# A change to a kernel

A Trainium2 kernel in Tile for eight cores. Each change is traced through the code before it is run; then its result is given, and at the end why.

## The inputs

From the reference program:

~~~python
D_MODEL = 1024
BATCH = 1
SEQ = 1024
DEPTH = 2
N_MIXERS = 2
RMS_EPS = 1e-6
LN_EPS = 1e-5
GMLP_EXPAND = 2
GMLP_WIDTH = GMLP_EXPAND * D_MODEL
GMLP_CHUNK = 128
GMLP_GROUPS = 8
GMLP_GROUP_WIDTH = GMLP_WIDTH // GMLP_GROUPS
HEAD_DIM = 64
HEADS_PER_GROUP = D_MODEL // HEAD_DIM
DILATED_GROUPS = ((128, 1), (512, 4), (2048, 16))
N_DIL_GROUPS = len(DILATED_GROUPS)
ATTN_WIDTH = HEADS_PER_GROUP * HEAD_DIM
ATTN_BLOCK = 128
ROPE_THETA = 10000.0
N_A_LAYERS = (DEPTH + 1) // 2
N_B_LAYERS = DEPTH // 2
kernel_name = "hybrid_gmlp_dilated_attn_trunk"
_drawn_inputs = setup_float32
def setup_float32(seed: int = 0) -> dict:
    key = jax.random.key(0)
    ks = jax.random.split(key, 12)
    D = D_MODEL
    x = jax.random.normal(ks[0], (BATCH, SEQ, D), jnp.float32)
    norm_pre = 1.0 + 0.05 * jax.random.normal(ks[1], (DEPTH, D), jnp.float32)
    norm_post = 1.0 + 0.05 * jax.random.normal(ks[2], (DEPTH, D), jnp.float32)
    a_w_in = jax.random.normal(ks[3], (N_A_LAYERS, D, 3 * GMLP_WIDTH), jnp.float32) * D ** -0.5
    a_ln_g = 1.0 + 0.05 * jax.random.normal(ks[4], (N_A_LAYERS, GMLP_WIDTH), jnp.float32)
    a_ln_b = 0.02 * jax.random.normal(ks[5], (N_A_LAYERS, GMLP_WIDTH), jnp.float32)
    a_w_s = jax.random.normal(ks[6], (N_A_LAYERS, GMLP_GROUPS, GMLP_CHUNK, GMLP_CHUNK), jnp.float32) * GMLP_CHUNK ** -0.5
    a_b_s = 1.0 + 0.1 * jax.random.normal(ks[7], (N_A_LAYERS, GMLP_GROUPS, GMLP_CHUNK), jnp.float32)
    a_w_out = jax.random.normal(ks[8], (N_A_LAYERS, GMLP_WIDTH, D), jnp.float32) * GMLP_WIDTH ** -0.5
    b_w_in = jax.random.normal(ks[9], (N_B_LAYERS, D, N_DIL_GROUPS * 3 * ATTN_WIDTH + ATTN_WIDTH), jnp.float32) * D ** -0.5
    b_w_out = jax.random.normal(ks[10], (N_B_LAYERS, ATTN_WIDTH, D), jnp.float32) * ATTN_WIDTH ** -0.5
    return {"x": x, "norm_pre": norm_pre, "norm_post": norm_post,
            "a_w_in": a_w_in, "a_ln_g": a_ln_g, "a_ln_b": a_ln_b, "a_w_s": a_w_s,
            "a_b_s": a_b_s, "a_w_out": a_w_out, "b_w_in": b_w_in, "b_w_out": b_w_out}
def setup_float32(seed=0):
    import zlib
    import numpy as np
    out = dict(_drawn_inputs(seed))
    spreads = {}
    factors = {'a_ln_b': 5.168}
    for name, (base, spread) in spreads.items():
        noise = np.random.default_rng([zlib.crc32(name.encode()), seed]).standard_normal(out[name].shape)
        drawn = base * np.exp(spread * noise) if base else spread * noise
        out[name] = __import__('jax').numpy.asarray(drawn.astype(out[name].dtype))
    for name, factor in factors.items():
        out[name] = (out[name] * factor).astype(out[name].dtype)
    return out
def setup_inputs():
    return {k: jnp.asarray(v).astype(jnp.bfloat16) for k, v in setup_float32(0).items()}
~~~

## The kernel

This version passes the check below.

~~~python
import numpy as np
import ml_dtypes
import concourse.bass as bass
from concourse import mybir
from concourse.replica_groups import get_cc_xor_peer_info
BF = mybir.dt.bfloat16
F32 = mybir.dt.float32
I32 = mybir.dt.int32
AF = mybir.ActivationFunctionType
OP = mybir.AluOpType
GROUPS = [list(range(8))]
D = 1024
S = 1024
BIG = 1e30
NEGINF = -3e38
LANES = 3
def input_shard_spec():
    m = ("core_a", "core_b", "hbm")
    return {
        "a_ln_g": (None, m),
        "a_ln_b": (None, m),
        "a_w_s": (None, m, None, None),
        "a_b_s": (None, m, None),
    }
def _tables():
    bf = ml_dtypes.bfloat16
    inv = (1.0 / (np.float32(10000.0) ** (np.arange(0, 64, 2, dtype=np.float32) / np.float32(64)))).astype(np.float32)
    ang = np.arange(S, dtype=np.float32)[:, None] * inv[None, :]
    cos = np.tile(np.cos(ang).T, (4, 1))
    sin = np.tile(np.sin(ang).T, (4, 1))
    rot = np.zeros((128, 128), np.float32)
    for h in range(2):
        for i in range(32):
            rot[h * 64 + 32 + i, h * 64 + i] = -1.0
            rot[h * 64 + i, h * 64 + 32 + i] = 1.0
    i = np.arange(128)[:, None]
    j = np.arange(128)[None, :]
    add = lambda ok: np.where(ok, 0.0, -BIG)
    cur, prev = j <= i, j >= i
    res = i % 4 == j % 4
    m01 = np.concatenate([add(prev), add(cur)], 1)
    m2 = np.concatenate([add(res), add(res & cur)], 1)
    small = np.concatenate([np.eye(128, dtype=np.float32), rot], 1).astype(bf)
    big = np.concatenate([cos, sin, m01, m2], 1).astype(bf)
    to_dil = (np.arange(32)[None, :] == i // 4).astype(np.float32)
    to_tok = (np.arange(131)[None, :] - 3 == 4 * (i % 32)).astype(np.float32)
    four = np.arange(4)[None, :]
    small = np.concatenate([small, to_tok.astype(bf)], 1)
    pair = np.concatenate([i % 64 == j % 64, to_dil, i % 4 == four, i // 32 == four, i % 32 == j % 32], 1).astype(np.float32)
    return small, big, pair
def kernel(tc, ins, outs):
    nc = tc.nc
    out = outs[0]
    x = ins["x"]
    PE, ACT, DVE, POOL, SP = nc.tensor, nc.scalar, nc.vector, nc.gpsimd, nc.sync
    small_np, big_np, pair_np = _tables()
    smalld = nc.inline_tensor(small_np, name="ktabs")
    bigd = nc.inline_tensor(big_np, name="ktabb")
    paird = nc.inline_tensor(pair_np, name="ktabp")
    pid = nc.sync.partition_id()
    with tc.sbuf_pool(name="per", bufs=1) as per, tc.sbuf_pool(name="rot2", bufs=2) as r2, tc.psum_pool(name="ps", bufs=1) as psp:
        def bank(shape=(128, 512), dt=F32, tag="ps", nm="bk"):
            return psp.tile(list(shape), dt, name=nm, tag=tag, bufs=6 if tag == "ps" else 2)
        small = per.tile([128, small_np.shape[1]], BF, name="small")
        big = per.tile([128, big_np.shape[1]], BF, name="big")
        ptab = per.tile([128, pair_np.shape[1]], F32, name="ptab")
        pair, to_dil, is_res, is_blk, quad = (ptab[:, a:b] for a, b in ((0, 128), (128, 160), (160, 164), (164, 168), (168, 296)))
        ident, rot, to_tok = small[:, 0:128], small[:, 128:256], small[:, 256:387]
        cos, sin = big[:, 0:1024], big[:, 1024:2048]
        m01, m2 = big[:, 2048:2304], big[:, 2304:2560]
        wout = per.tile([128, 16, D], BF, name="wout")
        bw = per.tile([128, 8, 10, 128], BF, name="bw")
        bwo = per.tile([128, 8, D], BF, name="bwo")
        mhalf = per.tile([128, 8], F32, name="mhalf")
        POOL.memset(mhalf[:], -0.5)
        ones = per.tile([128, 128], BF, name="ones")
        POOL.memset(ones[:], 1.0)
        wide = per.tile([128, 512], BF, name="wide")
        POOL.memset(wide[:], 0.0)
        gP = per.tile([128, 512], BF, name="gP")
        gQ = per.tile([128, 512], BF, name="gQ")
        gF = per.tile([128, 512], BF, name="gF")
        gF4 = per.tile([128, 256], BF, name="gF4")
        x1q = [per.tile([128, 256], F32, name=f"x1q{q}") for q in range(2)]
        xo = [per.tile([128, 512], BF, name=f"xo{h}") for h in range(2)]
        xq = [per.tile([128, 512], BF, name=f"xq{h}") for h in range(2)]
        x1 = [per.tile([128, 512], F32, name=f"x1{h}") for h in range(2)]
        s4 = [per.tile([128, 4], F32, name=f"s4{h}") for h in range(2)]
        h2T = [per.tile([128, 8, 8, 64], BF, name="h2T0"), per.tile([128, 8, 2, 8, 32], BF, name="h2T1")]
        st = per.tile([128, 8, 6], F32, name="st")
        stall = [per.tile([128, 8, 4, 6], F32, name=f"stall{h}") for h in range(2)]
        yR = [per.tile([128, 8, 2, 64], BF, name=f"yR{h}") for h in range(2)]
        h2s = [per.tile([128, 2, 4, 64], BF, name=f"h2s{h}") for h in range(2)]
        def rsqrt(pool, a, n, nm):
            y = pool.tile([128, n], F32, name="rq" + nm)
            POOL.tensor_tensor(y[:], a[:], mhalf[:, 0:n], OP.pow)
            return y
        class Exchange:
            def __init__(self, dst, pieces=1):
                self.dst = dst
                self.cm = tc.collective(replica_groups=GROUPS, shared_outs=[dst], sems=pieces)
                self.cc = self.cm.__enter__()
            def send(self, d_ap, s_ap, **kw):
                inc = self.cc.remote_dma_broadcast_einops(d_ap, s_ap, remote_sem=self.cc.sems[0], **kw)
                self.cc.wait_inc(self.cc.sems[0], inc, acquire=[self.dst])
                self.cm.__exit__(None, None, None)
            def send_pieces(self, d_aps, s_aps, **kw):
                incs = [self.cc.remote_dma_broadcast_einops(d, s, remote_sem=sem, **kw) for d, s, sem in zip(d_aps, s_aps, self.cc.sems)]
                for d, inc, sem in zip(d_aps, incs, self.cc.sems):
                    self.cc.wait_inc(sem, inc, acquire=[d])
                self.cm.__exit__(None, None, None)
        ms_cm = tc.manual_schedule(engines={mybir.EngineType.PE, mybir.EngineType.Activation, mybir.EngineType.DVE, mybir.EngineType.Pool})
        ms_cm.__enter__()
        pa_cm = tc.sbuf_pool(name="pa", bufs=1)
        pa = pa_cm.__enter__()
        pa2_cm = tc.sbuf_pool(name="pa2", bufs=2)
        pa2 = pa2_cm.__enter__()
        xn = pa.tile([128, 8, D], BF, name="xn")
        yA = [pa.tile([128, 8, 2, 64], BF, name=f"yA{h}") for h in range(2)]
        wv = pa.tile([128, 8, 256], BF, name="wv")
        wu = pa.tile([128, 8, 256], BF, name="wu")
        wz = pa.tile([128, 8, 256], BF, name="wz")
        g0 = pa.tile([128, 8], BF, name="g0")
        g0f = pa.tile([128, 8], F32, name="g0f")
        win = ins["a_w_in"]
        loads = []
        def load(dst, src):
            return SP.dma_start(dst, src)
        def big_load(dst, src):
            i = load(dst, src)
            if len(loads) >= LANES:
                tc.add_manual_dep(i.ins, loads[-LANES].ins.name, mybir.DependencyInfo(mybir.DependencyClass.Sync, mybir.DependencyReason.DATA), reason="few loads in flight")
            loads.append(i)
        def loadx(c):
            load(xn[:, c, :], x[0, c * 128:(c + 1) * 128, :])
        def loadw(t, off):
            load(t[:], win[0, :, bass.ds(pid * 256 + off, 256)].rearrange("(k p) n -> p k n", p=128))
        wsn = pa.tile([128, 128], BF, name="wsn")
        lng = pa.tile([128, 2], BF, name="lng")
        lnb = pa.tile([128, 2], BF, name="lnb")
        bsB = pa.tile([128, 128], BF, name="bsB")
        def halves(n):
            return slice(n * 64, n * 64 + 64), slice(n * 512, n * 512 + 512)
        smalls = []
        smalls.append(lambda: load(ptab[:], paird[:, :]))
        for n in range(2):
            ps_, cs = halves(n)
            smalls.append(lambda ps_=ps_, cs=cs: load(xo[0][ps_, :], x[0, bass.ds(pid * 64, 64), cs]))
            smalls.append(lambda ps_=ps_, cs=cs: load(gQ[ps_, :], ins["norm_pre"][1:2, cs].partition_broadcast(64)))
            smalls.append(lambda ps_=ps_, cs=cs: load(gP[ps_, :], ins["norm_post"][0:1, cs].partition_broadcast(64)))
        for n in range(2):
            ps_, cs = halves(n)
            for q in range(2):
                smalls.append(lambda n=n, q=q, cs=cs: load(xo[1][n * 64 + q * 32:n * 64 + q * 32 + 32, :], x[0, bass.ds(pid * 32 + 512 + 256 * q, 32), cs]))
            smalls.append(lambda ps_=ps_, cs=cs: load(gF[ps_, :], ins["norm_post"][1:2, cs].partition_broadcast(64)))
        with nc.allow_non_contiguous_dma(reason="small per-channel vectors"):
            loadx(0)
            load(small[:], smalld[:, :])
            loadx(1)
            load(g0[:], ins["norm_pre"][0, :].rearrange("(k p) -> p k", p=128))
            loadx(2)
            loadw(wv, 2048)
            loadx(3)
            loadx(4)
            loadw(wz, 4096)
            loadx(5)
            loadx(6)
            loadx(7)
            load(wsn[:], ins["a_w_s"][0, 0, :, :])
            load(lng[:], ins["a_ln_g"][0, :].rearrange("(c p) -> p c", p=128))
            load(lnb[:], ins["a_ln_b"][0, :].rearrange("(c p) -> p c", p=128))
            loadw(wu, 0)
            load(bsB[:], ins["a_b_s"][0, 0:1, :].partition_broadcast(128))
        wo3 = ins["a_w_out"][0].rearrange("(k p) n -> p k n", p=128)
        for k in range(16):
            big_load(wout[:, k, :], wo3[:, k, :])
            if k % 2:
                smalls.pop(0)()
        bwin = ins["b_w_in"][0]
        JS = [0, 1, 3, 4, 6, 7, 2, 5, 8, 9]
        for j, src in enumerate(JS):
            for k in range(0, 8, 4):
                big_load(bw[:, k:k + 4, j, :], bwin[k * 128:k * 128 + 512, bass.ds(pid * 128 + src * 1024, 128)].rearrange("(k p) n -> p k n", p=128))
            if smalls:
                smalls.pop(0)()
            if j == 1:
                big_load(big[:, 0:1024], bigd[:, 0:1024])
                big_load(big[:, 1024:2048], bigd[:, 1024:2048])
            if j == 3:
                load(big[:, 2048:2560], bigd[:, 2048:2560])
        while smalls:
            smalls.pop(0)()
        for c in range(4):
            load(gF4[c * 32:c * 32 + 32, :], ins["norm_post"][1:2, c * 256:c * 256 + 256].partition_broadcast(32))
        bo3 = ins["b_w_out"][0].rearrange("(k p) n -> p k n", p=128)
        for k in range(8):
            big_load(bwo[:, k, :], bo3[:, k, :])
        hT = pa.tile([128, 8, S], BF, name="hT")
        vsb = pa.tile([128, 8, 256], BF, name="vsb")
        vh = pa.tile([128, 8, 256], BF, name="vh")
        DVE.tensor_copy(g0f[:], g0[:])
        def fold(t, ks, eng):
            for k in ks:
                if eng is ACT:
                    ACT.activation(t[:, k, :], t[:, k, :], AF.Copy, scale=g0f[:, k:k + 1])
                else:
                    DVE.tensor_scalar(t[:, k, :], t[:, k, :], g0f[:, k:k + 1], None, OP.mult)
        rs_of = {}
        def sq_x(c, eng):
            junk = pa2.tile([128, D], BF, name="junk")
            ss = pa2.tile([128, 1], F32, name="ss", bufs=4)
            rs = pa2.tile([128, 1], F32, name="rs", bufs=4)
            if eng is ACT:
                ACT.activation(junk[:], xn[:, c, :], AF.Square, accum_out=ss[:])
            else:
                DVE.scalar_tensor_tensor(junk[:], xn[:, c, :], 1.0, xn[:, c, :], OP.mult, OP.mult, accum_out=ss[:])
            POOL.tensor_scalar(rs[:], ss[:], 1.0 / D, 1e-6, OP.mult, OP.add)
            POOL.tensor_tensor(rs[:], rs[:], mhalf[:, 0:1], OP.pow)
            rs_of[c] = rs
        tps = {}
        def scale_x(c):
            DVE.tensor_scalar(xn[:, c, :], xn[:, c, :], rs_of[c][:], None, OP.mult)
        def tr_x(c):
            tps[c] = bank((128, 8, 128), BF, nm="tp")
            for k in range(8):
                PE.transpose(tps[c][:, k, :], xn[:, c, k * 128:(k + 1) * 128], ident)
        def evac_x(c, eng):
            (DVE.tensor_copy if eng is DVE else ACT.copy)(hT[:, :, c * 128:(c + 1) * 128], tps[c][:])
        def vpart(c):
            vp = bank((128, 256))
            for k in range(8):
                PE.matmul(vp[:], hT[:, k, c * 128:(c + 1) * 128], wv[:, k, :], start=(k == 0), stop=(k == 7))
            ACT.activation(vsb[:, c, :], vp[:], AF.Gelu)
        def bn(c):
            DVE.bn_stats(st[:, c, :], vsb[:, c, :])
        def stats_send(ex, h):
            ex.send(stall[h][:].rearrange("p r c s -> p r (c s)"), st[:, 4 * h:4 * h + 4, :].rearrange("p c s -> p (c s)"), repeat="R p f -> S p R f")
        def proj_A(w, h, ct, mid=()):
            p = bank()
            for k in range(8):
                if k == 4:
                    for f in mid:
                        f()
                PE.matmul(p[:], w[:, k, ct * 128:(ct + 1) * 128], hT[:, k, h * 512:h * 512 + 512], start=(k == 0), stop=(k == 7))
            return p
        def zpart(h, ct, later=None):
            zp = proj_A(wz, h, ct)
            zt = pa2.tile([128, 512], BF, name="zt")
            ACT.activation(zt[:], zp[:], AF.Tanh, scale=0.5)
            zz = pa2.tile([128, 512], BF, name=f"zz{ct}")
            f = lambda: DVE.scalar_tensor_tensor(zz[:], zt[:], 1.0, zp[:], OP.add, OP.mult)
            f() if later is None else later.append(f)
            return zz
        vn = {}
        def vnorm_stats(h):
            mv = pa2.tile([128, 4, 2], F32, name="mv")
            for c in range(4):
                DVE.bn_aggr(mv[:, c, :], stall[h][:, :, c, :])
            ve = pa2.tile([128, 4], F32, name="ve")
            DVE.tensor_scalar(ve[:], mv[:, :, 1], 1e-5, None, OP.add)
            vn[h] = mv, rsqrt(pa2, ve, 4, "v")
        def vnorm(h):
            mv, rsv = vn[h]
            nmr = pa2.tile([128, 4], F32, name="nmr")
            def one(c):
                DVE.tensor_scalar(vh[:, 4 * h + c, :], vsb[:, 4 * h + c, :], rsv[:, c:c + 1], nmr[:, c:c + 1], OP.mult, OP.add)
            return [lambda: DVE.scalar_tensor_tensor(nmr[:], mv[:, :, 0], -1.0, rsv[:], OP.mult, OP.mult)] + [lambda c=c: one(c) for c in range(4)]
        def spatial(h, ct, zz):
            sp = bank((128, 4, 128))
            for c in range(4):
                PE.matmul(sp[:, c, :], vh[:, 4 * h + c, ct * 128:(ct + 1) * 128], wsT[:], start=True, stop=True)
            sv = pa2.tile([128, 4, 128], BF, name="sv")
            DVE.scalar_tensor_tensor(sv[:], sp[:], hg[:, ct:ct + 1], t2[:, ct:ct + 1, :].to_broadcast([128, 4, 128]), OP.mult, OP.add)
            svz = pa2.tile([128, 512], BF, name=f"svz{ct}")
            DVE.tensor_tensor(svz[:], sv[:].rearrange("p c t -> p (c t)"), zz[:], OP.mult)
            return svz
        ugs = {}
        def upart(h, ct, svz, mid=()):
            up = proj_A(wu, h, ct, mid)
            ug = pa2.tile([128, 512], BF, name="ug")
            ACT.activation(ug[:], up[:], AF.Gelu)
            ugs[h, ct] = ug
            if svz is not None:
                umul(h, ct, svz)
        def umul(h, ct, svz):
            ug = ugs[h, ct]
            if h == 0:
                DVE.tensor_tensor(yA[h][:, :, ct, :], ug[:].rearrange("p (s t) -> p s t", s=8), svz[:].rearrange("p (s t) -> p s t", s=8), OP.mult)
            else:
                a, b = (t[:].rearrange("p (q s t) -> p s q t", q=2, s=8) for t in (ug, svz))
                DVE.tensor_tensor(yA[h][:, :, ct, :].rearrange("p s (q t) -> p s q t", q=2), a, b, OP.mult)
        def out_proj(h, mid=()):
            y2 = bank(tag="oz", nm="y2")
            for kk in range(16):
                if kk == 5:
                    for f in mid:
                        f()
                for n in range(2):
                    PE.matmul(y2[n * 64:n * 64 + 64, :], yR[h][:, kk // 2, kk % 2, :], wout[:, kk, n * 512:(n + 1) * 512], start=(kk == 0), stop=(kk == 15))
            return y2
        def mid_norm(h, mid=(), fill=()):
            y2 = out_proj(h, mid)
            s3 = s4[h]
            yp = r2.tile([128, 512], BF, name="yp")
            DVE.tensor_tensor(yp[:], y2[:], gP[:], OP.mult)
            junkb = r2.tile([128, 512], BF, name="junk5")
            ACT.activation(junkb[:], yp[:], AF.Square, accum_out=s3[:, 2:3])
            junk = r2.tile([128, 512], BF, name="junk5")
            ACT.activation(junk[:], y2[:], AF.Square, accum_out=s3[:, 0:1])
            junkc = r2.tile([128, 512], BF, name="junk6")
            DVE.scalar_tensor_tensor(junkc[:], yp[:], 2.0, xo[h][:], OP.mult, OP.mult, accum_out=s3[:, 1:2])
            if h == 1:
                ex_h2[1] = Exchange(h2T[1][:], 2)
            yield
            pp = bank((128, 4), tag="oz", nm="pp")
            PE.matmul(pp[:], pair, s3[:], start=True, stop=True)
            c3 = r2.tile([128, 4], F32, name="c3")
            a = r2.tile([128, 1], F32, name="a0")
            DVE.tensor_scalar(a[:], pp[:, 0:1], 1.0 / D, 1e-6, OP.mult, OP.add)
            DVE.tensor_scalar(c3[:], pp[:], 1.0 / D, None, OP.mult)
            sx = r2.tile([128, 1], F32, name="sx")
            DVE.tensor_scalar(sx[:], pp[:, 3:4], 1.0 / D, 1e-6, OP.mult, OP.add)
            rs = rsqrt(r2, a, 1, "m")
            yq = r2.tile([128, 512], BF, name="yq")
            DVE.tensor_tensor(yq[:], yp[:], gQ[:], OP.mult)
            for _ in range(2):
                fill and fill.pop(0)()
            t = r2.tile([128, 1], F32, name="tm")
            DVE.tensor_scalar(t[:], c3[:, 2:3], rs[:], c3[:, 1:2], OP.mult, OP.add)
            v = r2.tile([128, 1], F32, name="vm")
            DVE.tensor_scalar(v[:], t[:], rs[:], sx[:], OP.mult, OP.add)
            rs2 = rsqrt(r2, v, 1, "n")
            for _ in range(2):
                fill and fill.pop(0)()
            r12 = r2.tile([128, 1], F32, name="r12")
            DVE.tensor_tensor(r12[:], rs[:], rs2[:], OP.mult)
            d1 = r2.tile([128, 128], BF, name="d1")
            d2 = r2.tile([128, 128], BF, name="d2")
            DVE.tensor_scalar(d2[:], ident, rs2[:], None, OP.mult)
            DVE.tensor_scalar(d1[:], ident, r12[:], None, OP.mult)
            yield
            tph = bank((128, 4, 2, 64), tag="oz", nm="tph")
            for dj in range(4):
                PE.matmul(tph[:, dj, :, :].rearrange("p n t -> p (n t)"), xq[h][:, dj * 128:dj * 128 + 128], d2[:], start=True, stop=False)
                PE.matmul(tph[:, dj, :, :].rearrange("p n t -> p (n t)"), yq[:, dj * 128:dj * 128 + 128], d1[:], start=False, stop=True)
            ACT.copy(h2s[h][:].rearrange("p n d t -> p d n t"), tph[:])
            if h == 0:
                ex_h2[h].send_pieces([h2T[h][:, 4 * n:4 * n + 4] for n in range(2)], [h2s[h][:, n] for n in range(2)], repeat="R p k t -> S p k R t")
            else:
                ex_h2[h].send_pieces([h2T[h][:, 4 * n:4 * n + 4] for n in range(2)], [h2s[h][:, n].rearrange("p k (q t) -> p k q t", q=2) for n in range(2)], repeat="R p k q t -> S p k q R t")
            while fill:
                fill.pop(0)()
            DVE.scalar_tensor_tensor(x1[h][:], yp[:], rs[:], xo[h][:], OP.mult, OP.add)
            if h == 1:
                for q in range(2):
                    for c in range(4):
                        r0 = c // 2 * 64 + q * 32
                        SP.dma_start(x1q[q][c * 32:c * 32 + 32, :], x1[1][r0:r0 + 32, c % 2 * 256:c % 2 * 256 + 256])
            yield
        def a2a(ex, h):
            ex.send(yR[h][:].rearrange("p r c t -> p r (c t)"), yA[h][:].rearrange("p r c t -> p r (c t)"), rearrange="R P S F -> S P R F")
        ex_h2 = {}
        wsm = pa.tile([128, 128], BF, name="wsm")
        wsT = pa.tile([128, 128], BF, name="wsT")
        hbs = pa.tile([128, 128], F32, name="hbs")
        hg = pa.tile([128, 2], F32, name="hg")
        hb = pa.tile([128, 2], F32, name="hb")
        t2 = pa.tile([128, 2, 128], F32, name="t2")
        def spatial_weight():
            wsTp = bank((128, 128), BF, nm="wsTp")
            PE.transpose(wsTp[:], wsm[:], ident)
            DVE.tensor_copy(wsT[:], wsTp[:])
            DVE.tensor_scalar(hbs[:], bsB[:], 0.5, None, OP.mult)
            DVE.tensor_scalar(hg[:], lng[:], 0.5, None, OP.mult)
            DVE.tensor_scalar(hb[:], lnb[:], 0.5, None, OP.mult)
        def spatial_bias():
            rsp = bank((128, 128))
            PE.matmul(rsp[:], ones[:], wsT[:], start=True, stop=True)
            for ct in range(2):
                DVE.scalar_tensor_tensor(t2[:, ct, :], rsp[:], hb[:, ct:ct + 1], hbs[:], OP.mult, OP.add)
        def own_tokens(h):
            DVE.tensor_tensor(xq[h][:], xo[h][:], gQ[:], OP.mult)
            junk = r2.tile([128, 512], BF, name="junk5")
            ACT.activation(junk[:], xo[h][:], AF.Square, accum_out=s4[h][:, 3:4])
        warm = pa.tile([128, 1], F32, name="warm")
        ACT.activation(warm[:], mhalf[:, 0:1], AF.Gelu)
        ex = Exchange(stall[0][:])
        scratch = bank(nm="scratch")
        for _ in range(9):
            PE.matmul(scratch[:], ones[:], wide[:], start=True, stop=True)
        sq_x(0, ACT)
        sq_x(1, ACT)
        scale_x(0)
        tr_x(0)
        scale_x(1)
        DVE.tensor_copy(g0f[:], g0[:])
        sq_x(2, ACT)
        tr_x(1)
        evac_x(0, DVE)
        fold(wv, range(0, 5), DVE)
        fold(wv, range(5, 8), ACT)
        sq_x(3, ACT)
        scale_x(2)
        sq_x(4, ACT)
        vpart(0)
        evac_x(1, DVE)
        tr_x(2)
        vpart(1)
        sq_x(5, ACT)
        evac_x(2, DVE)
        scale_x(3)
        tr_x(3)
        bn(0)
        vpart(2)
        sq_x(6, ACT)
        evac_x(3, DVE)
        scale_x(4)
        tr_x(4)
        bn(1)
        sq_x(7, ACT)
        vpart(3)
        scale_x(5)
        tr_x(5)
        POOL.affine_select(wsm[:], wsn[:], [[-1, 128]], OP.is_ge, 0.0, base=0, channel_multiplier=1)
        fold(wz, range(0, 8), DVE)
        bn(2)
        bn(3)
        stats_send(ex, 0)
        evac_x(4, DVE)
        fold(wu, range(0, 4), ACT)
        scale_x(6)
        zz0 = zpart(0, 0, zf0 := [])
        tr_x(6)
        evac_x(5, DVE)
        scale_x(7)
        fold(wu, range(4, 8), ACT)
        spatial_weight()
        ex = Exchange(yR[0][:])
        zz1 = zpart(0, 1, zf0)
        evac_x(6, ACT)
        vnorm_stats(0)
        spatial_bias()
        tr_x(7)
        upart(0, 0, None)
        for f in vnorm(0):
            f()
        zf0.pop(0)()
        svs = [spatial(0, 0, zz0)]
        zf0.pop(0)()
        svs.append(spatial(0, 1, zz1))
        umul(0, 0, svs[0])
        upart(0, 1, svs[1])
        a2a(ex, 0)
        vpart(4)
        evac_x(7, DVE)
        bn(4)
        vpart(5)
        bn(5)
        vpart(6)
        bn(6)
        vpart(7)
        bn(7)
        ex = Exchange(stall[1][:])
        stats_send(ex, 1)
        own_tokens(0)
        m0 = mid_norm(0, (), fill := [])
        ex_h2[0] = Exchange(h2T[0][:], 2)
        vnorm_stats(1)
        next(m0)
        z10 = zpart(1, 0, zf := [])
        fill[:0] = vnorm(1) + zf
        next(m0)
        z11 = zpart(1, 1, zf)
        fill.append(zf[1])
        upart(1, 0, None, [lambda: next(m0)])
        svs = [spatial(1, 0, z10), spatial(1, 1, z11)]
        umul(1, 0, svs[0])
        upart(1, 1, svs[1])
        ex = Exchange(yR[1][:])
        a2a(ex, 1)
        pa2_cm.__exit__(None, None, None)
        pa_cm.__exit__(None, None, None)
        with tc.sbuf_pool(name="pb", bufs=1, reuse_waits="tile") as pb, tc.sbuf_pool(name="pb2", bufs=2, reuse_waits="tile") as pb2:
            qk = {(g, w): pb.tile([128, S], BF, name=f"qk{g}{w}") for g in range(3) for w in range(2)}
            V0 = pb.tile([128, 8, 128], BF, name="V0")
            V12 = pb.tile([128, 8, 2, 128], BF, name="V12")
            zzb = [pb.tile([128, 512], BF, name=f"zzb{h}") for h in range(2)]
            yB = [pb.tile([128, 512], BF, name=f"yB{h}") for h in range(2)]
            yR2 = pb.tile([128, 8, 64], BF, name="yRb")
            yRq = pb.tile([128, 2, 8, 32], BF, name="yRq")
            xf = wout[:, 0:4, :].rearrange("p a (b f) -> p (a b) f", b=2)
            xfq = wout[:, 4:8, :].rearrange("p a (b f) -> p (a b) f", b=4).rearrange("p (q r) f -> p q r f", q=2)
            def hk(h, k):
                return h2T[h][:, k].rearrange("p r t -> p (r t)") if h == 0 else h2T[h][:, k].rearrange("p q r t -> p (q r t)")
            def perm(ap):
                return ap.rearrange("p (i r) -> p r i", r=4)
            roped = {}
            def P(hf, g, w, *mid):
                p = bank()
                for k in range(8):
                    if k == 6:
                        for f in mid:
                            f()
                    PE.matmul(p[:], bw[:, k, g * 2 + w, :], hk(hf, k), start=(k == 0), stop=(k == 7))
                raw = pb2.tile([128, 512], BF, name="raw")
                ACT.copy(raw[:], p[:])
                ra = pb2.tile([128, 512], BF, name="ra")
                rb = pb2.tile([128, 512], BF, name="rb")
                ts_ = slice(hf * 512, hf * 512 + 512)
                DVE.tensor_tensor(rb[:], raw[:], sin[:, ts_], OP.mult)
                while rests:
                    rests.pop(0)()
                exps()
                (DVE if hf == 0 else POOL).tensor_tensor(ra[:], raw[:], cos[:, ts_], OP.mult)
                roped[hf, g, w] = ra, rb
            def R(hf, g, w):
                ra, rb = roped[hf, g, w]
                rp = bank()
                PE.matmul(rp[:], rot, rb[:], start=True, stop=True)
                if g == 0:
                    DVE.tensor_tensor(qk[g, w][:, hf * 512:hf * 512 + 512], rp[:], ra[:], OP.add)
                else:
                    dv = qk[g, w][:].rearrange("p (r n i) -> p r n i", r=4, n=2)[:, :, hf, :]
                    DVE.tensor_tensor(dv, perm(rp[:]), perm(ra[:]), OP.add)
            def qblocks(hf, g):
                if g == 0:
                    return [(b - 4 * hf, b, b > 0) for b in range(4 * hf, 4 * hf + 4)]
                return [(r, 2 * r + hf, hf == 1) for r in range(4)]
            def scores(hf, g, e, mx, zs, split):
                q, kx = qk[g, 0], qk[g, 1]
                mk = m2 if g == 2 else m01
                blks = qblocks(hf, g)[e:e + 2]
                tl = [bank(nm="s0"), bank(nm="s1")]
                for i, (li, qb, hp) in enumerate(blks):
                    k0, nn = (qb * 128 - 128, 256) if hp else (qb * 128, 128)
                    for h in range(2):
                        hs = slice(h * 64, h * 64 + 64)
                        PE.matmul(tl[h][:, i * 256:i * 256 + nn], q[hs, qb * 128:qb * 128 + 128], kx[hs, k0:k0 + nn], start=(i == 0), stop=True, skip_group_check=True)
                sc = {}
                nm = pb2.tile([128, 2, 2], F32, name="nm", bufs=3)
                def maxima(i):
                    li, qb, hp = blks[i]
                    nn = 256 if hp else 128
                    for h in range(2):
                        sc[h, li] = pb2.tile([128, 256], F32, name="sc", bufs=8)
                        DVE.tensor_tensor_reduce(sc[h, li][:, 0:nn], tl[h][:, i * 256:i * 256 + nn], mk[:, 256 - nn:256], 1.0, NEGINF, OP.add, OP.max, accum_out=mx[:, h * 4 + li:h * 4 + li + 1])
                def rest():
                    maxima(1)
                    DVE.tensor_scalar(nm[:], mx.rearrange("p (h b) -> p h b", h=2)[:, :, e:e + 2], -0.125, None, OP.mult)
                maxima(0)
                if split:
                    rests.append(rest)
                else:
                    rest()
                def one(h, li, nn):
                    pt = pb2.tile([128, 256], BF, name="pt", bufs=26) if nn == 256 else pb2.tile([128, 128], BF, name="ps", bufs=18)
                    ACT.activation(pt[:, 0:nn], sc[h, li][:, 0:nn], AF.Exp, bias=nm[:, h, li - e:li - e + 1], scale=0.125, accum_out=zs[:, h * 4 + li:h * 4 + li + 1])
                    pts[hf, g, h, li] = pt
                for li, qb, hp in blks:
                    for h in range(2):
                        pend.append(lambda h=h, li=li, nn=256 if hp else 128: one(h, li, nn))
            pend = []
            rests = []
            def exps(n=4):
                while pend and n:
                    pend.pop(0)()
                    n -= 1
            pts = {}
            def to_dilated(S0, MZ):
                ex_ = pb2.tile([128, 4, 4, 4], F32, name="exd")
                DVE.tensor_tensor(ex_[:], S0[:].rearrange("p (c b) -> p b c", b=4).unsqueeze(3).to_broadcast([128, 4, 4, 4]),
                                  is_res.unsqueeze(1).unsqueeze(1).to_broadcast([128, 4, 4, 4]), OP.mult)
                def move():
                    bm = bank((128, 16), nm="bm")
                    for b in range(4):
                        PE.matmul(bm[32 * b:32 * b + 32, :], to_dil, ex_[:, b, :, :].rearrange("p c r -> p (c r)"), start=True, stop=True, tile_position=(0, 32 * b))
                    DVE.tensor_copy(MZ[:, :, 0, :], bm[:].rearrange("p (s x) -> p s x", s=2))
                return move
            def weights(MZ):
                M = pb2.tile([128, 8], F32, name="Mj")
                DVE.tensor_reduce(M[:], MZ[:, 0, :, :].rearrange("p g x -> p x g"), mybir.AxisListType.X, OP.max)
                d = pb2.tile([128, 3, 8], F32, name="dj")
                DVE.tensor_tensor(d[:], MZ[:, 0, :, :], M[:].unsqueeze(1).to_broadcast([128, 3, 8]), OP.subtract)
                e = pb2.tile([128, 3, 8], F32, name="ej")
                exps(2)
                ACT.activation(e[:], d[:], AF.Exp, scale=0.125)
                exps()
                yield
                w = pb2.tile([128, 3, 8], F32, name="wj")
                DVE.tensor_tensor(w[:], e[:], MZ[:, 1, :, :], OP.mult)
                zt = pb2.tile([128, 8], F32, name="zj")
                DVE.tensor_reduce(zt[:], w[:].rearrange("p g x -> p x g"), mybir.AxisListType.X, OP.add)
                DVE.reciprocal(zt[:], zt[:])
                a = pb2.tile([128, 3, 8], F32, name="aj")
                DVE.scalar_tensor_tensor(a[:], e[:], 0.5, zt[:].unsqueeze(1).to_broadcast([128, 3, 8]), OP.mult, OP.mult)
                yield a
            def to_tokens(a):
                ex_ = pb2.tile([128, 4, 4, 2], BF, name="ext")
                DVE.tensor_tensor(ex_[:], a[:, 0, :].rearrange("p (h r) -> p r h", h=2).unsqueeze(2).to_broadcast([128, 4, 4, 2]),
                                  is_blk.unsqueeze(1).unsqueeze(3).to_broadcast([128, 4, 4, 2]), OP.mult)
                def move():
                    bm = bank((128, 8), nm="bm")
                    for r in range(4):
                        PE.matmul(bm[:], to_tok[:, 3 - r:131 - r], ex_[:, r, :, :].rearrange("p b h -> p (b h)"), start=(r == 0), stop=(r == 3))
                    a0 = pb2.tile([128, 4, 2], F32, name="a0t")
                    DVE.tensor_copy(a0[:].rearrange("p b h -> p (b h)"), bm[:])
                    return a0
                return move
            def diagonals(hf, g, ag, eng=DVE):
                dg = {}
                for li, qb, hp in qblocks(hf, g):
                    for h in range(2):
                        dg[li, h] = pb2.tile([128, 128], BF, name="dg", bufs=24)
                        (DVE if li == 3 else eng).tensor_scalar(dg[li, h][:], ident, ag(h, li), None, OP.mult)
                return dg
            def weighted_banks(hf, g, dg):
                units = [(li, qb, kb, 128 * (hp and kb == qb)) for li, qb, hp in qblocks(hf, g) for kb in ((qb - 1, qb) if hp else (qb,))]
                for u0 in range(0, len(units), 2):
                    us = units[u0:u0 + 2]
                    tp = bank((128, 2, 2, 128), nm="tw")
                    for u, (li, qb, kb, off) in enumerate(us):
                        for h in range(2):
                            PE.matmul(tp[:, u, h, :], pts[hf, g, h, li][:, off:off + 128], dg[li, h][:], start=True, stop=True, skip_group_check=True)
                    n = len(us)
                    pw = pb2.tile([128, 2, 2, 128], BF, name="pw", bufs=12)
                    turn[0] += 1
                    (ACT.copy if turn[0] % 3 else DVE.tensor_copy)(pw[:, 0:n], tp[:, 0:n])
                    yield g, pw, us
            turn = [0]
            def add_values(O, bk, started, q=None):
                g, pw, us = bk
                for u, (li, qb, kb, off) in enumerate(us):
                    for h in range(2):
                        hs = slice(h * 64, h * 64 + 64)
                        lv = V0[:, kb, hs] if g == 0 else V12[:, kb, g - 1, hs]
                        if g == 0:
                            c = li if q is None else li % 2
                            dst, p = O[hs, c * 128:c * 128 + 128], pw[:, u, h, :]
                        elif q is None:
                            dst, p = perm(O[hs, :])[:, li, :], pw[:, u, h, :]
                        else:
                            dst, p = perm(O[hs, 0:256])[:, li, :], pw[:, u, h, q * 64:q * 64 + 64]
                        PE.matmul(dst, lv, p, start=h not in started, stop=True, skip_group_check=True)
                        started.add(h)
            def v0proj(hf, *mid):
                vp = bank((128, 512))
                for b in range(4):
                    if b == 3 - hf:
                        for f in mid:
                            f()
                    for k in range(8):
                        PE.matmul(vp[:, b * 128:b * 128 + 128], hk(hf, k)[:, b * 128:b * 128 + 128], bw[:, k, 6, :], start=(k == 0 and b == 0), stop=(k == 7), skip_group_check=True)
                return lambda eng: eng(V0[:, 4 * hf:4 * hf + 4, :].rearrange("p b n -> p (b n)"), vp[:])
            def v12proj(hf, r0):
                vp = bank((128, 2, 256))
                for e in range(2):
                    for k in range(8):
                        PE.matmul(vp[:, e, :], hk(hf, k)[:, r0 + e::4], bw[:, k, 7:9, :].rearrange("p j n -> p (j n)"), start=(k == 0 and e == 0), stop=(k == 7), skip_group_check=True)
                vdst = V12[:].rearrange("p (r n) g k -> p r n (g k)", n=2)[:, r0:r0 + 2, hf, :]
                return lambda eng: eng(vdst, vp[:])
            def zproj(hf):
                p = bank(nm="zb")
                for k in range(8):
                    PE.matmul(p[:], bw[:, k, 9, :], hk(hf, k), start=(k == 0), stop=(k == 7))
                zt = pb2.tile([128, 512], BF, name="ztb", bufs=1)
                yield
                ACT.activation(zt[:], p[:], AF.Tanh, scale=0.5)
                yield
                DVE.scalar_tensor_tensor(zzb[hf][:], zt[:], 1.0, p[:], OP.add, OP.mult)
                yield
            def gather0(ex, srcs):
                cc = ex.cc
                for arm in tc.SwitchCoreId([mybir.EngineType.Pool], n=128):
                    r = arm.logical % 8
                    to = get_cc_xor_peer_info(arm.logical, r)
                    for q in range(2):
                        cc.remote_dma(xfq[:, q, r, :], srcs[q][:], remote_sem=cc.sems[q], pid=to.peer_pid, routing_id=to.peer_routing_id, dma_engine_mask=to.peer_dma_mask)
                    if r == 0:
                        inc = sum(get_cc_xor_peer_info(arm.logical + p, p).peer_dma_mask.bit_count() for p in range(8))
                        for q in range(2):
                            cc.wait_inc(cc.sems[q], inc, acquire=[xfq[:, q]])
                ex.cm.__exit__(None, None, None)
                ov = out[0].rearrange("(h r t) f -> h t r f", h=4, t=32)
                for q in range(2):
                    for c in range(4):
                        (SP, ACT)[c % 2].dma_start(ov[2 + q][:, :, c * 256:c * 256 + 256], xfq[c * 32:c * 32 + 32, q])
            def finish_quarter(q):
                o2 = bank((128, 256), tag="oz", nm="o2q")
                for k in range(8):
                    for c in range(4):
                        PE.matmul(o2[c * 32:c * 32 + 32, :], yRq[:, q, k, :], bwo[:, k, c * 256:c * 256 + 256], start=(k == 0), stop=(k == 7), tile_position=(0, 32 * c))
                yield
                ss = pb2.tile([128, 1], F32, name="ssq")
                junk = pb2.tile([128, 256], BF, name="junkq", bufs=1)
                ACT.activation(junk[:], o2[:], AF.Square, accum_out=ss[:])
                og = pb2.tile([128, 256], F32, name="ogq")
                DVE.tensor_tensor(og[:], o2[:], gF4[:], OP.mult)
                yield
                pp = bank((128, 4), nm="ppq")
                PE.matmul(pp[:, 0:1], quad, ss[:], start=True, stop=True)
                a = pb2.tile([128, 1], F32, name="aq")
                DVE.tensor_scalar(a[:], pp[:, 0:1], 1.0 / D, 1e-6, OP.mult, OP.add)
                rs = rsqrt(pb2, a, 1, "q")
                x2 = pb2.tile([128, 256], BF, name="x2q")
                DVE.scalar_tensor_tensor(x2[:], og[:], rs[:], x1q[q][:], OP.mult, OP.add)
                yield x2
            def finish(hf, mid=(), fill=()):
                o2 = bank(tag="oz", nm="o2")
                for k in range(8):
                    if k == 6:
                        for f in mid:
                            f()
                    for n in range(2):
                        PE.matmul(o2[n * 64:n * 64 + 64, :], yR2[:, k, :], bwo[:, k, n * 512:(n + 1) * 512], start=(k == 0), stop=(k == 7))
                ss = pb2.tile([128, 1], F32, name="ssb")
                junk = pb2.tile([128, 512], BF, name="junkb", bufs=1)
                ACT.activation(junk[:], o2[:], AF.Square, accum_out=ss[:])
                ex = Exchange(xf)
                yield
                pp = bank((128, 4), tag="oz", nm="ppb")
                PE.matmul(pp[:, 0:1], pair, ss[:], start=True, stop=True)
                a = pb2.tile([128, 1], F32, name="ab")
                DVE.tensor_scalar(a[:], pp[:, 0:1], 1.0 / D, 1e-6, OP.mult, OP.add)
                og = pb2.tile([128, 512], F32, name="og", bufs=1)
                DVE.tensor_tensor(og[:], o2[:], gF[:], OP.mult)
                rs = rsqrt(pb2, a, 1, "b")
                for f in fill:
                    f()
                yield
                x2 = pb2.tile([128, 512], BF, name="x2", bufs=1)
                DVE.scalar_tensor_tensor(x2[:], og[:], rs[:], x1[hf][:], OP.mult, OP.add)
                ex.send(xf, x2[:], repeat="R p f -> S p R f")
                ov = out[0].rearrange("(h r t) f -> h t r f", h=2, t=64)
                for n in range(2):
                    SP.dma_start(ov[0][:, :, n * 512:(n + 1) * 512], xf[n * 64:n * 64 + 64, :, :])
                yield
            def front(hf, t1, t2, t3, t4):
                S0 = pb2.tile([128, 16], F32, name="S0")
                MZ = pb2.tile([128, 2, 3, 8], F32, name="MZ")
                def Sc(g, e, split=False):
                    mx, zs = (S0[:, 0:8], S0[:, 8:16]) if g == 0 else (MZ[:, 0, g, :], MZ[:, 1, g, :])
                    return lambda: scores(hf, g, e, mx, zs, split)
                def Ro(g, w):
                    return lambda: R(hf, g, w)
                moves = []
                def dil():
                    moves.append(to_dilated(S0, MZ))
                def undil():
                    moves[0]()
                P(hf, 0, 0)
                t1()
                P(hf, 0, 1, Ro(0, 0))
                t2()
                P(hf, 1, 0, Ro(0, 1))
                t3()
                P(hf, 1, 1, Ro(1, 0), Sc(0, 0, True))
                t4()
                if hf == 0:
                    side = mid_norm(1, [exps, Ro(1, 1), Sc(0, 2)], [Sc(1, 2), lambda: None, lambda: P(hf, 2, 1, Ro(2, 0))])
                    next(side)
                    P(hf, 2, 0, Sc(1, 0, True))
                    next(side)
                    v0proj(hf, Ro(2, 1), dil)(ACT.copy)
                    exps()
                    next(side)
                    Sc(2, 0)()
                    v12proj(hf, 0)(DVE.tensor_copy)
                    Sc(2, 2)()
                    exps()
                    undil()
                    w = weights(MZ)
                    next(w)
                else:
                    P(hf, 2, 0, Ro(1, 1), Sc(0, 2, True))
                    P(hf, 2, 1, Ro(2, 0), Sc(1, 0, True))
                    side = finish(0, [exps, Sc(1, 2), Ro(2, 1), dil])
                    next(side)
                    exps()
                    v0 = v0proj(hf, Sc(2, 0), exps)
                    Sc(2, 2)()
                    v0(DVE.tensor_copy)
                    undil()
                    w = weights(MZ)
                    next(w)
                    v12proj(hf, 0)(DVE.tensor_copy)
                    next(side)
                z = zproj(hf)
                next(z)
                next(z)
                v12 = v12proj(hf, 2)
                a = next(w)
                move0 = to_tokens(a)
                d1 = diagonals(hf, 1, lambda h, li: a[:, 1, h * 4 + li:h * 4 + li + 1])
                d2 = diagonals(hf, 2, lambda h, li: a[:, 2, h * 4 + li:h * 4 + li + 1], POOL)
                for _ in side:
                    pass
                return move0, d1, d2, [lambda: v12(ACT.copy), lambda: next(z)]
            def tail(hf, move0, d1, d2, late):
                O = bank(tag="oz", nm="O")
                started = set()
                bks = []
                def run(g, dg):
                    for bk in weighted_banks(hf, g, dg):
                        bks.append(bk)
                        if len(bks) > 3 and len(bks) % 2 == 0:
                            for b in bks[-4:-2]:
                                add_values(O, b, started)
                        yield
                turn[0] = 0
                yield from run(1, d1)
                for f in late:
                    f()
                a0 = move0()
                d0 = diagonals(hf, 0, lambda h, li: a0[:, li, h:h + 1])
                yield from run(2, d2)
                yield from run(0, d0)
                ex = Exchange(yR2[:])
                for bk in bks[-2:]:
                    add_values(O, bk, started)
                DVE.tensor_tensor(yB[hf][:], O[:], zzb[hf][:], OP.mult)
                ex.send(yR2[:], yB[hf][:].rearrange("p (s t) -> p s t", s=8), rearrange="R P S F -> S P R F")
            none = lambda: None
            def tail_quarters(move0, d1, d2, late):
                bks = []
                Oq = [bank(tag="oz", nm="Oq")]
                started = set()
                def run(gen, n=4):
                    for _, bk in zip(range(n), gen):
                        bks.append(bk)
                        if len(bks) > 5 and len(bks) % 2 == 0:
                            for b in bks[-6:-4]:
                                add_values(Oq[0], b, started, 0)
                turn[0] = 0
                g1 = weighted_banks(1, 1, d1)
                run(g1, 2)
                late[0]()
                run(g1, 2)
                a0 = move0()
                d0 = diagonals(1, 0, lambda h, li: a0[:, li, h:h + 1])
                run(weighted_banks(1, 2, d2))
                late[1]()
                g0 = weighted_banks(1, 0, d0)
                run(g0, 2)
                ex = Exchange(yRq[:], 2)
                late = [bk for _, bk in zip(range(2), g0)]
                for b in bks[-4:]:
                    add_values(Oq[0], b, started, 0)
                def send(q):
                    c = slice(q * 256, q * 256 + 256)
                    DVE.tensor_tensor(yB[1][:, c], Oq[q][:, 0:256], zzb[1][:, c], OP.mult)
                    inc = ex.cc.remote_dma_broadcast_einops(yRq[:, q], yB[1][:, c].rearrange("p (s t) -> p s t", s=8), remote_sem=ex.cc.sems[q], rearrange="R P S F -> S P R F")
                    ex.cc.wait_inc(ex.cc.sems[q], inc, acquire=[yRq[:, q]])
                send(0)
                Oq.append(bank(tag="oz", nm="Oq"))
                started = set()
                for b in bks[:8] + late:
                    add_values(Oq[1], b, started, 1)
                send(1)
                ex.cm.__exit__(None, None, None)
                ex = Exchange(xfq, 2)
                scratch = bank(nm="scratch")
                for _ in range(3):
                    PE.matmul(scratch[:], ones[:], wide[:], start=True, stop=True)
                f = [finish_quarter(q) for q in range(2)]
                next(f[0])
                next(f[0])
                next(f[1])
                x2 = [next(f[0])]
                next(f[1])
                x2.append(next(f[1]))
                ms_cm.__exit__(None, None, None)
                gather0(ex, x2)
            tl0 = tail(0, *front(0, none, lambda: own_tokens(1), none, none))
            def some(n):
                return lambda: [next(tl0, None) for _ in range(n)]
            tail_quarters(*front(1, some(3), some(3), some(3), some(4)))
~~~

## The check

Each version is built for the chip and then run in the instruction-level simulator with its race detector on. The run must end, and the outputs must be finite and agree with the reference within bounds. A version can fail by a data race, a semaphore race, a deadlock, NaN or inf, wrong values, a read of memory that it has not written, or a refusal by the build. The simulator fills memory that was never written with NaN and refuses most reads of bytes that still belong to an earlier tile. Tile gives a tile its slot at its first write; tiles of one tag take their slots in the order in which the code first writes them, while other ready work may be reordered; a deadlock over slots is found when the kernel is built.

## Change 1, to the kernel above

~~~diff
--- before.py
+++ after.py
@@ -504,13 +504,15 @@
                     PE.matmul(p[:], bw[:, k, g * 2 + w, :], hk(hf, k), start=(k == 0), stop=(k == 7))
                 raw = pb2.tile([128, 512], BF, name="raw")
                 ACT.copy(raw[:], p[:])
+                if hf == 1:
+                    exps(2)
                 ra = pb2.tile([128, 512], BF, name="ra")
                 rb = pb2.tile([128, 512], BF, name="rb")
                 ts_ = slice(hf * 512, hf * 512 + 512)
                 DVE.tensor_tensor(rb[:], raw[:], sin[:, ts_], OP.mult)
                 while rests:
                     rests.pop(0)()
-                exps()
+                exps(4 - 2 * hf)
                 (DVE if hf == 0 else POOL).tensor_tensor(ra[:], raw[:], cos[:, ts_], OP.mult)
                 roped[hf, g, w] = ra, rb
             def R(hf, g, w):
@@ -544,14 +546,18 @@
                     for h in range(2):
                         sc[h, li] = pb2.tile([128, 256], F32, name="sc", bufs=8)
                         DVE.tensor_tensor_reduce(sc[h, li][:, 0:nn], tl[h][:, i * 256:i * 256 + nn], mk[:, 256 - nn:256], 1.0, NEGINF, OP.add, OP.max, accum_out=mx[:, h * 4 + li:h * 4 + li + 1])
+                def negate(i, n):
+                    DVE.tensor_scalar(nm[:, :, i:i + n], mx.rearrange("p (h b) -> p h b", h=2)[:, :, e + i:e + i + n], -0.125, None, OP.mult)
                 def rest():
                     maxima(1)
-                    DVE.tensor_scalar(nm[:], mx.rearrange("p (h b) -> p h b", h=2)[:, :, e:e + 2], -0.125, None, OP.mult)
+                    negate(1, 1)
                 maxima(0)
                 if split:
+                    negate(0, 1)
                     rests.append(rest)
                 else:
-                    rest()
+                    maxima(1)
+                    negate(0, 2)
                 def one(h, li, nn):
                     pt = pb2.tile([128, 256], BF, name="pt", bufs=26) if nn == 256 else pb2.tile([128, 128], BF, name="ps", bufs=18)
                     ACT.activation(pt[:, 0:nn], sc[h, li][:, 0:nn], AF.Exp, bias=nm[:, h, li - e:li - e + 1], scale=0.125, accum_out=zs[:, h * 4 + li:h * 4 + li + 1])
@@ -726,7 +732,6 @@
                 rs = rsqrt(pb2, a, 1, "b")
                 for f in fill:
                     f()
-                yield
                 x2 = pb2.tile([128, 512], BF, name="x2", bufs=1)
                 DVE.scalar_tensor_tensor(x2[:], og[:], rs[:], x1[hf][:], OP.mult, OP.add)
                 ex.send(xf, x2[:], repeat="R p f -> S p R f")
~~~

### Trace

1. Hunks in order.
 - `P`: for `hf == 1`, `exps(2)` is inserted after `ACT.copy(raw...)`, and the later call becomes `exps(4 - 2 * hf)`. It touches the ACT order and tags `pt`, `sc`, `nm`.
 - `scores`: the `nm` write becomes `negate(i, n)` on a column range. A split call writes column 0 at once and column 1 in `rest`; an unsplit call runs `maxima(1)` then `negate(0, 2)`.
 - `finish`: the middle `yield` is removed, so `x2`, `ex.send(xf, ...)` and the two SP stores come one `next` earlier.

2. Indices of `negate`. `nm` is [128, 2, 2]. `mx` has 8 columns, viewed as h=2, b=4. `negate(0,1)` at e=2 reads b=2 and writes `nm[:, :, 0:1]`; `negate(1,1)` reads b=3 and writes `nm[:, :, 1:2]`. Both sides are [128, 2, 1]. `one` reads `nm[:, h, li - e:li - e + 1]`. In `qblocks`, li runs 0..3 in both forms (`b - 4 * hf`, or `r`), so li - e equals i. `negate(0,2)` is the old expression. `maxima(i)` writes columns h*4+li for both heads, so each negate follows the maxima that wrote its columns. The operands are fp32 SBUF on DVE with an immediate, which is an ordinary `tensor_scalar`.

3. Can the early `exps(2)` pop an entry whose `nm` column is unwritten? `pend` is FIFO, filled block by block with two heads each. Counting from the start of hf=0:
 - P(0,1,1) with split Sc(0,0): 4 pending, `negate(0,1)`, then the rest drains, then `exps(4)`, leaving 0.
 - mid_norm's `exps` finds none; Sc(0,2) gives 4.
 - P(0,2,0) with split Sc(1,0) gives 8; `exps(4)` leaves 4.
 - The fill's Sc(1,2) gives 8; P(0,2,1) leaves 4; the `exps()` after v0proj leaves 0.
 - Sc(2,0) and Sc(2,2) give 8; `exps()` leaves 4; `weights` runs `exps(2)` and `exps()`, leaving 0.
So hf=1 starts with `pend` empty.

4. hf=1 trips.
 - P(1,0,0), P(1,0,1), P(1,1,0): nothing is pending, and both calls are empty.
 - P(1,1,1): Sc(0,0,True) runs at k == 6, adding 4 entries and one rest. `exps(2)` pops block 0 for h=0 and h=1, which read `sc` from `maxima(0)` and `nm` column 0 from `negate(0, 1)`. Then `rests.pop(0)()` runs `maxima(1)` and `negate(1, 1)`, and the final `exps(2)` pops block 1. 0 remain.
 - P(1,2,0) with Sc(0,2,True) and P(1,2,1) with Sc(1,0,True) behave the same.
 - Each P has one split score, so an early pop never reaches block 1. The total stays 4 per P, so `to_dilated(S0, MZ)` in finish's mid still follows all eight g=0 exponentials that fill the Z columns.

5. Does the wait structure around `nm` close a cycle? The two columns interleave at a stride of two elements, so a tracker going by address range could make `negate(1,1)` wait for the two early Exp reads. Those reads need `raw`'s copy ahead of them on ACT, plus `sc` and `nm` column 0 from DVE instructions traced before. The copy needs PE's `p`, whose last matmuls follow the score matmuls. None of these needs the later DVE instruction, so at worst DVE waits for two Exps. A precise tracker sees disjoint bytes. Either way there is neither a race nor a cycle.

6. Does the earlier first write of `nm` run out of its 3 slots? By step 3, a `scores` call finds at most 4 entries pending from one previous call, as when Sc(1,0) finds Sc(0,2) outstanding. With the new tile that is two live of three. Every older tile's readers were already traced, so the slot wait is satisfied by earlier ACT instructions.

7. `pt` slots (26 and 18). In hf=1 all blocks are 256 wide: 3 groups × 4 × 2 = 24. hf=0's six wide tiles would make 30, so some must be free first. `tl0` yields 2 + 2 + 4 = 8 banks. `some(3)` three times makes 9 calls, so the tail is exhausted at t3, before P(1,1,1) makes the first hf=1 Exp. Its PE reads of the old `pts` are already traced, so the earlier Exps meet no later reader. `sc` has 8 slots and at most 8 outstanding in step 3; its order is unchanged.

8. PSUM banks. `tl` is read by `maxima(0)` in scores and `maxima(1)` in rest, in the old places relative to `p` and to the following matmul groups. DVE's `rb` needs only `raw`, which is copied before the early Exps. The six `ps` banks have the same first-write order, so no bank wait changes direction.

9. The generator after the removed yield. In hf=1, the first `next(side)` stops after `Exchange(xf)`. The second, after `v12proj(hf, 0)`, now runs `pp` through the stores and stops at the last yield. `for _ in side: pass` then ends it, so nothing runs twice or is skipped. `finish` is called only with hf=0, so the single-slot `x2` and `og` are written once.

10. Operands of the earlier `x2`: `og` and `rs` are written just above it. `x1[0]` was written in the third stage of `mid_norm(0)`, run by `upart(1, 0, None, [lambda: next(m0)])`. `xf` is `wout[:, 0:4, :]`, whose last reader is `out_proj(1)`, traced in front(0) before `Exchange(xf)`. That opening has not moved, so the permission for remote writes is as before.

11. Can the earlier `cc.wait_inc` block cores on each other? If it holds the Pool stream, it now precedes the Pool-made `d2` diagonals. Each core's send needs `x2`, hence DVE up to that line, `pp` on PE, and `rsqrt` on Pool before the send. The DVE work ahead (the V12 copy, the first part of `weights`, the MZ copy) uses PE and ACT work already traced, and the Pool `ra` products come earlier. No core needs its own `d2`, or a peer's later work, before sending. The wait may cost time but closes no cycle. `tl0`'s exchange was ended before this one opened, and the `yRq` exchange opens later, so the order of exchanges is kept.

12. The SP stores read `xf` after the acquire and write `ov[0]`, the first half of the tokens; `gather0` stores quarters `ov[2 + q]`. The x1q copies on SP were issued in front(0). The `oz` order remains O, o2, pp, Oq, and the last readers of o2 and pp precede `x2`, so Oq still finds free slots.

13. Forecast: the arithmetic is unchanged and every moved read has a producer traced earlier. The riskiest new access is the early Exp's read of `nm` column 0 while column 1 is still unwritten. `negate(0, 1)` together with an empty `pend` at each hf=1 split closes it. The remaining doubt is the builder's unseen treatment of the earlier collective wait. A pass is expected.

Verdict before the run: it passes the check (chance of passing: 90 in 100).

### Result

The version passed the check.

## Why change 1 passed

A near version read memory that it had not written, or went out of bounds:

~~~text
concourse.bass_interp.WorkerFailure: Worker process crashed during simulation: 1 (exit code 1), 2 (exit code 1), 3 (exit code 1), 4 (exit code 1), 5 (exit code 1), 6 (exit code 1), 7 (exit code 1), 8 (exit code 1)
Worker 1 raised RuntimeError: Attempt to read data for sbuf tensor nm_1479 (id: 285) accessed memory that's potentially conflicting with
- nm_1030 (line 542, id: 192)
~~~

From that version to this one:

~~~diff
--- before.py
+++ after.py
@@ -547,12 +547,16 @@
                         sc[h, li] = pb2.tile([128, 256], F32, name="sc", bufs=8)
                         DVE.tensor_tensor_reduce(sc[h, li][:, 0:nn], tl[h][:, i * 256:i * 256 + nn], mk[:, 256 - nn:256], 1.0, NEGINF, OP.add, OP.max, accum_out=mx[:, h * 4 + li:h * 4 + li + 1])
+                def negate(i, n):
+                    DVE.tensor_scalar(nm[:, :, i:i + n], mx.rearrange("p (h b) -> p h b", h=2)[:, :, e + i:e + i + n], -0.125, None, OP.mult)
                 def rest():
                     maxima(1)
-                    DVE.tensor_scalar(nm[:], mx.rearrange("p (h b) -> p h b", h=2)[:, :, e:e + 2], -0.125, None, OP.mult)
+                    negate(1, 1)
                 maxima(0)
                 if split:
+                    negate(0, 1)
                     rests.append(rest)
                 else:
-                    rest()
+                    maxima(1)
+                    negate(0, 2)
                 def one(h, li, nn):
                     pt = pb2.tile([128, 256], BF, name="pt", bufs=26) if nn == 256 else pb2.tile([128, 128], BF, name="ps", bufs=18)
~~~

The riskiest place is the new `exps(2)` in `P`, which now runs before `while rests:`. It pops the two heads of block 0 of the split score call. Each Exp takes `bias=nm[:, h, li - e:li - e + 1]`, so column 0 of that call's `nm` must already have a writer.

In the near version the only write was the `DVE.tensor_scalar(nm[:], ...)` inside `rest`, and a split call leaves `rest` queued in `rests`. Given the same early `exps(2)`, its first Exp would read `nm` before its first write. Tile gives a slot at the first write, so the read would meet bytes of an earlier tile of that tag. The message says this: a read of `nm_1479` conflicts with `nm_1030`. The message names the tiles, not the instruction, but the Exp in `one` is the only reader of that tile in the code.

Here `negate(0, 1)` follows `maxima(0)` at once under `if split:`. It writes column 0 for both heads from maxima just computed. Column 1 is read only by the later `exps(4 - 2 * hf)`, after `rest` has run `negate(1, 1)`. `pend` is empty before each split call in hf=1, so the early two pops never reach block 1.

The rule comes from the check's text and the message. In the passing kernel, the single `exps()` stood after `while rests:`.

On a chip. No chip run of this version is shown, and a pass in the simulator leaves that open.

The trace in hindsight. The forecast was right. Steps 3 and 4 decided it: `pend` is empty at hf=1's start, each split adds 4, the early call pops 2, and the rest runs before the other 2. Recounted: 8 tail banks from 2 + 2 + 4, ended by the ninth call, and 24 + 6 = 30 wide tiles against 26 slots. Step 11 reasoned on a guess that `wait_inc` might hold Pool; by default it only announces a count, and later accesses to the acquired buffer wait. The pass agrees with that; it does not show which of step 5's two kinds of tracking is used, and step 5 needs neither.

To carry over. When a queued consumer is moved ahead of a deferred block, check which writes that block still holds and whether every popped entry reads only what was written before it, counting the queue at each call.
